# A change to a kernel

A Trainium2 kernel in raw Bass. Each change is traced through the code before it is run; then its result is given, and at the end why.

## The inputs

From the reference program:

~~~python
D_MODEL = 1024
BATCH = 1
SEQ = 1024
DEPTH = 1
HEAD_DIM = 64
GRID_W = 64
N_MEM = 256
NA_HEADS = 6
NA_WIN_ROWS = 8
NA_WIN_COLS = 16
ML_HEADS = 4
ML_CHUNK = 64
GDN_HEADS = 6
GDN_CHUNK = 64
CONV_K = 5
N_DIR = 2
XA_HEADS = 4
XA_HEAD_DIM = D_MODEL // XA_HEADS
D_FF = 4 * D_MODEL
NA_WIDTH = NA_HEADS * HEAD_DIM
ML_WIDTH = ML_HEADS * HEAD_DIM
GDN_WIDTH = GDN_HEADS * HEAD_DIM
D_MIX = NA_WIDTH + ML_WIDTH + GDN_WIDTH
EPS = 1e-6
IN_SIZES = (NA_WIDTH, NA_WIDTH, NA_WIDTH,
            ML_WIDTH, ML_WIDTH, ML_WIDTH, ML_WIDTH, N_DIR * ML_HEADS, N_DIR * ML_HEADS,
            GDN_WIDTH, GDN_WIDTH, GDN_WIDTH, GDN_WIDTH, N_DIR * GDN_HEADS, N_DIR * GDN_HEADS)
IN_OFFSETS = tuple(int(o) for o in np.cumsum(IN_SIZES)[:-1])
P_IN = int(sum(IN_SIZES))
CHUNK = 64
Q_BLOCK = 128
PLE_DIM = 256
FOX_HEADS = 8
FOX_HEAD_DIM = 64
FOX_WIDTH = FOX_HEADS * FOX_HEAD_DIM
RWKV_HEADS = 8
RWKV_HEAD_DIM = 64
RWKV_WIDTH = RWKV_HEADS * RWKV_HEAD_DIM
DECAY_LORA = 64
def setup_inputs(seed=0):
    out = dict(first_inputs(seed))
    for name, value in second_inputs(seed + 1).items():
        if name != "x":
            out[name + "_2"] = value
    return out
def setup_inputs(seed=0):
    import zlib
    import numpy as np
    out = dict(_drawn_inputs(seed))
    spreads = {}
    factors = {'na_rel_bias': 6.281,
     'ml_i_bias': 5.462,
     'norm_xa_w': 4.864,
     'norm_mem_w': 3.556,
     'k_k_2': 2.744,
     'gn_g_2': 4.445,
     'gn_b_2': 23.249,
     'g_ple_2': 200.0,
     'g_ffn_2': 3.393,
     'conv_b_2': 3.298,
     'p_2': 8.0,
     'w_ple_gate_2': 8.0,
     'w_ple_up_2': 8.0}
    for name, (base, spread) in spreads.items():
        noise = np.random.default_rng([zlib.crc32(name.encode()), seed]).standard_normal(out[name].shape)
        drawn = base * np.exp(spread * noise) if base else spread * noise
        out[name] = jnp.asarray(drawn.astype(out[name].dtype))
    for name, factor in factors.items():
        out[name] = (out[name] * factor).astype(out[name].dtype)
    return out
~~~

## The kernel

This version passes the check below. Parts that the changes do not touch are left out, as marked.

~~~python
import math
from contextlib import ExitStack
import numpy as np
import concourse.bass as bass
from concourse import mybir
F32 = mybir.dt.float32
F32R = mybir.dt.float32r
ALU = mybir.AluOpType
ACT = mybir.ActivationFunctionType
AX = mybir.AxisListType
T = 1024
LEVELS = [2, 4, 8, 16, 32]
def constants():
# ... lines 14 to 16 left out
    out, at, col = [], {}, 0
# ... lines 18 to 21 left out
        at[name] = (col, a.shape[1])
# ... lines 23 to 39 left out
    c0 = np.clip(c - 8, 0, 48)
    win = (np.arange(64)[None, :] >= c0[:, None]) & (np.arange(64)[None, :] < c0[:, None] + 16)
# ... lines 42 to 55 left out
def param_columns():
    at, col = {}, 0
    for n, w in PARAM_NAMES + [("gq", 1), ("gk", 1), ("gates", 5), ("gdn_a", 12), ("gdn_dt", 12)]:
        at[n] = col
        col += w
    return at, col
def weight_order():
    def cols(name, c0, n, r0=0, nk=8, w=256):
# ... lines 64 to 72 stand in the diff
    for g in range(17):
        if g < 16:
            yield from cols("w_ff1", 256 * g, 256)
        if g:
            yield from cols("w_ff2", 0, 1024, r0=256 * (g - 1), nk=2, w=1024)
    for c0, n in ((0, 1024), (1024, 512), (1536, 128), (1544, 1792), (3336, 2048)):
        yield from cols("w_in_2", c0, n)
# ... lines 80 to 82 left out
    yield from cols("w_out_2", 0, 1024)
    for g in range(12):
        if g < 11:
            yield from cols("w_up_2", 256 * g, 256)
            yield from cols("w_up_2", 2816 + 256 * g, 256)
        if g:
            yield from cols("w_down_2", 0, 1024, r0=256 * (g - 1), nk=2, w=1024)
# ... lines 90 to 95 left out
    def up(self):
        self.n += 1
        return self.sem, self.step
    def at(self, i):
        return self.sem, (self.base + i + 1) * self.step
    def last(self):
        return self.sem, self.n * self.step
class Banks:
# ... lines 104 to 106 left out
    def take(self, key, ring):
        at = self.spot.get(ring, 0)
        self.spot[ring] = at + 1
        b = ring[at % len(ring)]
        assert key not in self.of, key
        self.of[key] = (b, self.turn[b])
        self.turn[b] += 1
        return self.ps[:, b, :]
    def __getitem__(self, key):
        return self.ps[:, self.of[key][0], :]
    def pair(self, key):
        b = self.of[key][0]
        return self.ps[:, b:b + 2, :]
    def room(self, key):
        b, n = self.of[key]
        return self.free[b], n
    def fill(self, key):
        return self.full[self.of[key][0]], 1
    def filled(self, key):
        b, n = self.of[key]
        return self.full[b], n + 1
    def empty(self, key):
        return self.free[self.of[key][0]], 1
# ... lines 130 to 132 left out
class Tile:
    def __init__(self, key, j, nk, b, m, half, f, hf, a, first, last):
        self.key, self.seg, self.j, self.nk, self.b, self.m = key, key[0], j, nk, b, m
        self.half, self.f, self.hf, self.a, self.first, self.last = half, f, hf, a, first, last
# ... lines 137 to 165 left out
def program(nc, D, out, S):
    cat = constants()[1]
    pat, pn = param_columns()
    pe, ve, ac, po, sp = nc.tensor, nc.vector, nc.scalar, nc.gpsimd, nc.sync
    with ExitStack() as ctx:
# ... lines 171 to 174 left out
        def sig(name, step=1):
            n, of = over[step].pop() if over[step] else (0, sem(name))
            sigs.append(Sig(of, step))
            sigs[-1].n = sigs[-1].base = sigs[-1].covered = n
            return sigs[-1]
        def dma_sig(name):
            return sig(name, 16)
# ... lines 182 to 192 left out
        WR = [place(f"wraw{i}", 4152 + 2048 * i, 2048) for i in range(2)]
        WH = [place(f"whi{i}", 8248 + 2048 * i, 2048, F32R) for i in range(2)]
        WL = [place(f"wlo{i}", 12344 + 2048 * i, 2048, F32R) for i in range(2)]
# ... lines 196 to 209 left out
        def hp(k, n=8):
            return HH[:, k * T:(k + 1) * T], HH[:, (n + k) * T:(n + k + 1) * T]
# ... lines 212 to 220 left out
        def PC(name, k=0, p0=0, p1=128):
            return PB[p0:p1, pat[name] + k:pat[name] + k + 1]
# ... lines 223 to 231 left out
        bk = Banks(PS, [sem(f"bank_filled{b}") for b in range(8)], [sem(f"bank_emptied{b}") for b in range(8)])
        RING, SUM0, SUM1 = (0, 1, 2, 3, 4, 5), (6,), (7,)
        s_wld = [sem(f"weights_loaded{i}") for i in range(2)]
        s_whi, s_wlo = sem("weights_high_part"), sem("weights_low_part")
        vo, ao, go = sig("vector_own_step"), sig("scalar_own_step"), sig("pool_own_step")
# ... lines 237 to 239 left out
        sq, ss, sa = sig("squared"), sig("squares_summed"), sig("squares_added")
        rln, rst = sig("root_log"), sig("root_done")
        rn, rhi, rlo, rlop = sig("normed"), sig("normed_high"), sig("normed_low_vector"), sig("normed_low_pool")
        lhi, llo = sig("part_high"), sig("part_low")
        lp = [dma_sig(f"part_in{i}") for i in range(4)]
        def next_phase():
            for s in sigs:
                if s.step == 16 and s.covered < s.n:
                    sp.wait_ge(*s.last())
                    s.covered = s.n
            nc.all_engine_barrier()
            for s in sigs:
                s.base = s.n
            bk.of.clear()
        order = list(weight_order())
# ... lines 255 to 260 stand in the diff
            w_at[0] += 1
            return j
        def wview(t, j):
            nk, n = order[j][2], order[j][4]
            return t[j % 2][:, 0:nk * n].rearrange("p (k c) -> p k c", k=nk)
        def sp_load(e, upto):
            while loaded[0] < min(upto, len(order)):
                j = loaded[0]
                loaded[0] += 1
# ... lines 270 to 283 stand in the diff
        def ve_cut(e, upto):
            while cut_v[0] < min(upto, len(order)):
                j = cut_v[0]
                cut_v[0] += 1
                m = order[j][2] * order[j][4]
                e.wait_ge(s_whi, j + 1)
                e.tensor_tensor(WL[j % 2][:, 0:m], WR[j % 2][:, 0:m], WH[j % 2][:, 0:m].bitcast(F32),
                                ALU.subtract).then_inc(s_wlo, 1)
        def fm(seg, name, c0, cols, nk=8, r0=0, tok=T, wmax=256, mcols=None):
            half, tiles = min(512, tok), []
            for a in range(0, cols, wmax):
                n = min(wmax, cols - a)
                j = wtile(name, r0, nk, c0 + a, n)
                bs = range(0, mcols or n, 128)
                for b in bs:
                    for hf in range(tok // half):
                        f = (a + b) // 128
                        tiles.append(Tile((seg, f, hf), j, nk, b, min(128, n - b), half, f, hf, a,
                                          b == 0 and hf == 0, b == bs[-1] and hf == tok // half - 1))
            return tiles
        def tm(seg, name, c0, cols, rows, nk=8, wmax=256):
            tiles = []
            for a in range(0, cols, wmax):
                n = min(wmax, cols - a)
                j = wtile(name, 0, nk, c0 + a, n)
                for i in range(rows):
                    tiles.append(Tile((seg, i, a), j, nk, 0, n, n, i, 0, a, i == 0, i == rows - 1))
            return tiles
        def pe_fm(e, t, x, ready=None, ring=None):
            ps = bk.take(t.key, ring or RING)
            wh, wl = wview(WH, t.j), wview(WL, t.j)
            sl, c = slice(t.hf * t.half, (t.hf + 1) * t.half), slice(t.b, t.b + t.m)
            o = ps[0:t.m, 0:t.half]
            if t.first:
                e.wait_ge(s_wlo, t.j + 1)
            e.wait_ge(*bk.room(t.key))
            for k in range(t.nk):
                if ready:
                    e.wait_ge(*ready(k))
                xh, xl = x(k)
                e.matmul(o, wh[:, k, c], xh[:, sl], start=(k == 0), stop=False)
                e.matmul(o, wl[:, k, c], xh[:, sl], start=False, stop=False)
                m = e.matmul(o, wh[:, k, c], xl[:, sl], start=False, stop=(k == t.nk - 1))
            m.then_inc(*bk.fill(t.key))
            if t.last:
                wend[t.j] = bk.filled(t.key)
        def pe_tm(e, t, x, ready=None, ring=None):
            ps = bk.take(t.key, ring or RING)
            wh, wl = wview(WH, t.j), wview(WL, t.j)
            r, o = slice(t.f * 128, (t.f + 1) * 128), ps[:, 0:t.m]
            if t.first:
                e.wait_ge(s_wlo, t.j + 1)
            e.wait_ge(*bk.room(t.key))
            for k in range(t.nk):
                if ready:
                    e.wait_ge(*ready(k))
                xh, xl = x(k)
# ... lines 341 to 355 left out
        def ac_square(e, q, buf, src, s0, nbuf):
            if q >= nbuf:
                e.wait_ge(*ss.at(s0 + q - nbuf))
            e.activation(buf, src, ACT.Square).then_inc(*sq.up())
# ... lines 360 to 389 left out
        def low_done(k):
            return rlop.at(PK.index(k)) if k in PK else rlo.at(VK.index(k))
        def ve_norm_steps(e, gain, rstd, bufs, r0=1):
            for k in range(9):
                if k < 8:
                    b = bufs[k % len(bufs)]
                    if k == 0:
                        e.wait_ge(*rst.at(r0))
# ... lines 398 to 400 left out
                if k - 1 in VK:
                    e.wait_ge(*rhi.at(k - 1))
                    e.tensor_tensor(hp(k - 1)[1], bufs[(k - 1) % len(bufs)], hp(k - 1)[0].bitcast(F32), ALU.subtract).then_inc(*rlo.up())
                yield
        def ve_norm(e, gain, rstd, bufs, r0=1):
            for _ in ve_norm_steps(e, gain, rstd, bufs, r0):
                pass
        def ac_high_of(e, k, bufs, n0=0):
            e.wait_ge(*rn.at(n0 + k))
            e.activation(hp(k)[0], bufs[k % len(bufs)], ACT.Copy).then_inc(*rhi.up())
# ... lines 411 to 413 left out
        def po_low(e, bufs):
            for k in PK:
                e.wait_ge(*rhi.at(k))
                e.tensor_tensor(hp(k)[1], bufs[k % len(bufs)], hp(k)[0].bitcast(F32), ALU.subtract).then_inc(*rlop.up())
# ... lines 418 to 429 left out
        def a1():
# ... lines 431 to 434 left out
            acc = [AF[:, 4 * T + 3084 + j * T:4 * T + 3084 + (j + 1) * T] for j in range(2)]
            sgb = [AF[:, 6 * T + 3084 + j * T:6 * T + 3084 + (j + 1) * T] for j in range(2)]
            RING3, MLR = (0, 1, 2), (3, 4, 5, 6, 7)
            def mk(k):
                return AF[:, 7 * T + 256 * k:7 * T + 256 * (k + 1)]
            def mp(k):
# ... lines 441 to 456 stand in the diff
                return R(off, 2048, 0, 4).rearrange("p (d t) -> p d t", d=2)
            def col(q):
                return R(colT + 64 * q, 64).rearrange("p (d c h) -> p d c h", d=2, c=8)
            rI, rF, rS, rM = rows(OT), rows(qT), rows(TMP), rows(RM)
            aC, mC, smC = (col(q) for q in range(3))
            Mend, Mprev, fC, gC, wC = (col(q) for q in range(3, 8))
# ... lines 463 to 472 left out
            def stage(t):
                if t in memory:
                    n = memory.index(t) % 4
                    return ACC[n // 2][:, 256 * (n % 2):256 * (n % 2) + 256]
                return AF[:, 512 * (no[t.key] % 4):512 * (no[t.key] % 4 + 1)]
            def out_sig(t):
                return xkv_out[memory.index(t) % 4] if t in memory else s_o[no[t.key] % 4]
            def room(t):
                n = memory.index(t) if t in memory else no[t.key]
                return out_sig(t).at(n // 4 - 1)
            def goes(t):
                ps = bk[t.key]
                if t.seg == "ml_v":
                    return va(t.f)[:, :, 0:64], ps[:, 0:256].rearrange("p (h d) -> p h d", h=4)
                if t.seg == "ml_kt":
                    return R(kTM + t.f * 256, 256), ps[:, 0:256]
                if t.seg in kept:
                    off = {"ml_q": qT, "ml_k": kT, "ml_o": oG}[t.seg]
                    return R(off + t.f * T + t.hf * 512, 512), ps
                if t.seg in by_rows:
                    return stage(t)[:, 0:t.m], ps[:, 0:t.m]
                return stage(t)[0:t.m, 0:t.half], ps[0:t.m, 0:t.half]
            def evacuation_waits(e, t):
                e.wait_ge(*bk.filled(t.key))
                if t.seg == "ml_v":
                    e.wait_ge(*ml_ones.at(0))
                elif t.seg == "ml_q":
# ... lines 500 to 512 stand in the diff
                elif t.key in by_vector:
                    evacuation_waits(e, t)
                    e.tensor_copy(*goes(t)).then_inc(*bk.empty(t.key))
# ... lines 516 to 521 stand in the diff
                    e.activation(b, bk[t.key], ACT.Sigmoid).then_inc(*zsig.up())
                elif t.key not in by_vector:
                    evacuation_waits(e, t)
                    o, i = goes(t)
                    f = ACT.Sigmoid if t.seg == "ml_o" else ACT.Copy
                    e.activation(o, i, f, scale={"na_q": -0.125, "ml_q": 0.125}.get(t.seg, 1.0)).then_inc(*bk.empty(t.key))
                if t.seg in kept:
                    return
                o = out_sig(t)
# ... lines 531 to 539 stand in the diff
                    e.dma_start(S[t.seg][t.f * 128:t.f * 128 + t.m, t.hf * 512:(t.hf + 1) * 512],
                                b[0:t.m, :]).then_inc(*o.up())
# ... lines 542 to 548 stand in the diff
                yield from rest(4)
                e.wait_ge(*ml_in.at(1))
                for s in cout:
                    e.wait_ge(*s.last())
                e.activation(rS, rF, ACT.Abs).then_inc(*ao.up())
                yield
                e.wait_ge(*ao.last())
# ... lines 556 to 564 left out
            def ve_gates(e):
# ... lines 566 to 568 left out
                for d in range(2):
                    st = slice(None, None, -1) if d else slice(None)
# ... lines 571 to 601 left out
                for g in range(2):
                    s_ = slice(64 * g, 64 * g + 64)
# ... lines 604 to 624 left out
            def at(base, q, g, c):
                return R(base + q * T + c * 128, 128, 64 * g, 64 * g + 64)
            def chunk(d, i):
                return 7 - i if d else i
            def pe_unit(e, d, i):
                c, u = chunk(d, i), (d, i)
                tok = slice(c * 128, (c + 1) * 128)
# ... lines 632 to 772 left out
            def ve_heads(e):
# ... lines 774 to 782 left out
                for f, hf in turned:
# ... lines 784 to 786 left out
                    e.scalar_tensor_tensor(g, bk["ml_y", f, hf], PC("ml_norm_w", f), g, ALU.mult,
# ... lines 788 to 790 left out
            def ac_heads(e):
# ... lines 792 to 798 left out
                e.activation(ssum, ssum, ACT.Ln, bias=EPS, scale=1 / 64).then_inc(*ao.up())
                e.wait_ge(*ao.last())
                e.activation(ssum, ssum, ACT.Exp, scale=-0.5).then_inc(*mh_root.up())
                yield
                yield
                for f in range(2):
                    yield
# ... lines 806 to 811 stand in the diff
                    pe_sum(e, "mem", k, msq[k % 2], 0, 0, 256, 1)
                for n, t in enumerate(memory):
                    (pe_tm if t.seg in by_rows else pe_fm)(e, t, mp, llo.at if n == 0 else None)
                    if 1 <= n <= 4:
                        for q in range(4 * n - 4, 4 * n):
                            pe_sum(e, "rms", q, sqb[q % 4], 7, 8, 512, 2)
                for t in conved:
# ... lines 819 to 825 stand in the diff
                    yield from units(e, pe_unit)
                    yield from pe_heads(e)
                together(tiles(late), beside())
            def ve_a1(e):
                e.wait_ge(*s_const.at(1))
                for k in range(8):
                    if k == 0:
                        e.wait_ge(*rst.at(0))
                    e.scalar_tensor_tensor(mk(k), mk(k), PC("norm_mem_w", k), mrstd, ALU.mult, ALU.mult).then_inc(*rn.up())
                ve_cut(e, 1)
# ... lines 836 to 838 left out
                normed = ve_norm_steps(e, lambda k: PC("norm_mix_w", k), rstd, bufs, 2)
                for n, t in enumerate(memory):
# ... lines 841 to 845 left out
                for t in conved:
                    if t.first:
                        ve_cut(e, t.j + 2)
                    if t.hf == 1:
                        a, x, g = acc[t.f % 2], raw[t.f % 3], sgb[t.f % 2]
                        e.wait_ge(*bk.emptied((t.seg, t.f, 0)))
                        e.wait_ge(*bk.emptied(t.key))
                        e.tensor_scalar(a, x[:, 0:T], PC("gdn_conv_w", t.f), None, ALU.mult).then_inc(*vo.up())
                        for tap in range(1, 5):
                            e.wait_ge(*vo.last())
                            m = e.scalar_tensor_tensor(a, x[:, tap:tap + T], PC("gdn_conv_w", 9 * tap + t.f), a,
# ... lines 857 to 860 left out
                def tiles(part):
                    for t in part:
                        ve_evacuate(e, t)
                        yield
                together(tiles(early), ve_gates(e))
# ... lines 866 to 868 left out
                together(tiles(late), beside())
            def ac_a1(e):
                e.dma_start(AF[:, 7 * T:9 * T].rearrange("p (k t) -> p k t", k=8),
                            D["memT"].rearrange("(k p) t -> p k t", p=128)).then_inc(*s_mem.up())
                e.dma_start(CB[:, :], D["consts"]).then_inc(*s_const.up())
                e.dma_start(PB[:, :], D["params"]).then_inc(*s_const.up())
                xt = D["xT"].rearrange("(k p) t -> p k t", p=128)
# ... lines 876 to 882 left out
                ac_cut(e, 1)
# ... lines 884 to 886 left out
                for n, t in enumerate(memory):
# ... lines 888 to 892 left out
                    elif n == 4:
                        ac_root(e, "rms", rstd, 512, 2)
                    elif n < 13:
                        ac_high_of(e, n - 5, bufs, 8)
                for t in conved:
                    if t.first:
                        ac_cut(e, t.j + 2)
# ... lines 900 to 906 left out
                    if t.hf == 1:
# ... lines 908 to 912 left out
                        e.dma_start(S["gd_qkv"][t.f * 128:(t.f + 1) * 128, :], g).then_inc(*cout[t.f % 2].up())
                def tiles(part):
                    for t in part:
                        ac_evacuate(e, t)
                        yield
                together(tiles(early), ac_gates(e))
# ... lines 919 to 921 left out
                together(tiles(late), beside())
            def po_a1(e):
# ... lines 924 to 926 left out
                e.wait_ge(*bk.filled(memory[-1].key))
# ... lines 928 to 932 left out
            def sp_a1(e):
                sp_load(e, late[-1].j + 3)
            pe_a1(pe), ve_a1(ve), ac_a1(ac), po_a1(po), sp_a1(sp)
        projected = len(sigs)
        cacc, csig, csil, cpad = sig("conv_done"), sig("conv_sigmoid"), sig("conv_silu"), sig("conv_padded")
        zsig, cout, xkv_out = sig("z_sigmoid"), [dma_sig(f"conv_out{i}") for i in range(2)], [dma_sig(f"xkv_out{i}") for i in range(4)]
        ml_in, ml_ones, ml_log, ml_rows = dma_sig("ml_in"), sig("ml_ones"), sig("ml_log"), sig("ml_rows")
# ... lines 940 to 946 stand in the diff
        RING8 = (0, 1, 2, 3, 4, 5, 6, 7)
        HELD = (6, 7)
        def head_norm(tag, OT, nf, heads, TMPo, dst, gain, gate, turn, half):
            w = heads * 64
            sqr, ssum = R(TMPo, 8 * w), R(TMPo + 8 * w, 8 * heads)
            ov = v6(R(OT, 8 * w))
# ... lines 953 to 990 left out
        def pe_na(e):
            qT, kT, BI, PX, TB = (nab[n] for n in ("q", "k", "BI", "PX", "TB"))
            for p in range(3):
# ... lines 994 to 1002 left out
                for r in range(18):
                    u = 16 * p + r
                    if r < 16:
                        key, r0 = ("na_s", p, r), na_window(r)
# ... lines 1007 to 1028 left out
                    if r >= 2:
                        r2 = r - 2
                        key, r0 = ("na_y", p, r2 // 8), na_window(r2)
# ... lines 1032 to 1034 left out
                        if r2 == 0:
                            e.wait_ge(*na_v.at(2 * p + 1))
# ... lines 1037 to 1107 left out
        def sp_na(e):
            qT, kT, vT, vS, PX, YO = (nab[n] for n in ("q", "k", "v", "vs", "PX", "YO"))
            rel = D["rel"].tensor
            for p in range(3):
# ... lines 1112 to 1116 left out
                e.dma_start(R(qT, T), S["na_q"][p * 128:(p + 1) * 128, :]).then_inc(*na_q.up())
                e.dma_start(R(kT, T), S["na_k"][p * 128:(p + 1) * 128, :]).then_inc(*na_k.up())
                if p:
                    e.wait_ge(*bk.filled(("na_y", p - 1, 1)))
                for off, t0, n in ((vT, 0, 8), (vS, 64, 7)):
                    e.dma_start(R(off, 128 * n).rearrange("p (i c) -> p i c", i=n),
                                S["na_v"][t0:t0 + 128 * n, p * 128:(p + 1) * 128].rearrange("(i p) c -> p i c", p=128)).then_inc(*na_v.up())
                for h in range(2):
                    e.wait_ge(*bk.emptied(("na_y", p, h)))
                    e.dma_start(S["y"][p * 128:(p + 1) * 128, h * 512:(h + 1) * 512], R(YO, 512)).then_inc(*na_out.up())
        def gdn():
# ... lines 1128 to 1134 left out
            def ac_in(e):
                e.dma_start(R(QKV, 9 * T).rearrange("p (k t) -> p k t", k=9),
                            S["gd_qkv"].rearrange("(k p) t -> p k t", p=128)).then_inc(*gd_in.up())
                e.dma_start(R(X0, T, 0, 24), S["gd_g"]).then_inc(*gd_in.up())
# ... lines 1139 to 1159 left out
            def ve_gates(e):
# ... lines 1161 to 1180 left out
                for b in range(2):
                    src = g96[EGL + b].rearrange("p (i d q g) -> p i d q g", i=8, d=2, g=2)
                    for g in range(2):
                        p = slice(64 * g, 64 * g + 64)
                        e.tensor_copy(ESJ[p, b::2, 0, :], src[p, :, 0, :, g]).then_inc(*vo.up())
                        e.tensor_copy(ESJ[p, 1 - b::2, 1, :], src[p, ::-1, 1, :, g]).then_inc(*vo.up())
# ... lines 1187 to 1231 left out
            def ve_unit_rows(e):
                for f in range(6):
                    src = R(QKV + f * T, T)
                    e.wait_ge(*un_root.at(f))
                    e.tensor_tensor(src, src, un_rt[f % 2], ALU.mult).then_inc(*un_done.up())
# ... lines 1237 to 1289 left out
            def pe_prep(e, n):
# ... lines 1291 to 1305 left out
                for at, f in ((0, 0), (192, 3)):
                    for q in range(3):
                        for c in range(2):
                            for g in range(2):
                                def tok(f):
# ... lines 1311 to 1344 left out
            def ve_prep(e, n):
# ... lines 1346 to 1352 left out
                pair = bk.pair(("gd_kk", n))
                e.wait_ge(*bk.filled(("gd_kk", n)))
                e.wait_ge(*gd_mask[d].at(s))
                e.tensor_tensor(halves(M), pair[:, :, 0:192], halves(M), ALU.mult).then_inc(*vo.up())
                at = halves(R(ats[d][s % 2], 384))
                m_done = vo.last()
                e.tensor_tensor(at, pair[:, :, 192:384], at, ALU.mult).then_inc(*bk.empty(("gd_kk", n)))
# ... lines 1360 to 1381 left out
            def ac_prep(e, n):
# ... lines 1383 to 1390 left out
                first = ao.last()
                e.activation(D2, Ym, ACT.Relu, scale=-1.0).then_inc(*ao.up())
                e.wait_ge(*first)
# ... lines 1394 to 1405 left out
                e.activation(halves(R(wks[d][s % 2], 384)), bk.pair(("gd_w", n))[:, :, 0:192], ACT.Copy).then_inc(*bk.empty(("gd_w", n)))
                yield
            def po_prep(e, n):
# ... lines 1409 to 1413 left out
                first = go.last()
                e.tensor_tensor(D2, D2, m6("V64" if d else "U64"), ALU.mult).then_inc(*go.up())
                e.wait_ge(*first)
# ... lines 1417 to 1430 left out
            def pe_scan(e, s):
                for k in (2 * s, 2 * s + 1):
# ... lines 1433 to 1453 left out
                    U = R(Us[s % 2][b], 384)
# ... lines 1455 to 1475 left out
            def ve_scan(e, s):
                for k in (2 * s, 2 * s + 1):
                    b = k % 2
                    U, pair = halves(R(Us[s % 2][b], 384)), bk.pair(("gd_a", k))
# ... lines 1480 to 1483 left out
                    e.tensor_tensor(U, U, pair[:, :, 0:192], ALU.subtract).then_inc(*gd_sub.up())
# ... lines 1485 to 1491 left out
                    e.tensor_tensor(ST_, FADE_, bk.pair(("gd_k", k))[:, :, 0:192], ALU.add).then_inc(*bk.empty(("gd_k", k)))
# ... lines 1493 to 1536 left out
            ac.dma_start(R(Z, 3 * T).rearrange("p (k t) -> p k t", k=3),
                         S["gd_z"].rearrange("(k p) t -> p k t", p=128)).then_inc(*gd_in.up())
# ... lines 1539 to 1552 left out
        na_q, na_k, na_v, na_rel, na_out = (dma_sig(f"na_{n}") for n in ("q_in", "k_in", "v_in", "rel_in", "out"))
# ... lines 1554 to 1567 left out
        def a2():
# ... lines 1569 to 1583 left out
            def ac_out(e):
                ac_parts(e, S["y"], 8, hp, bufs)
                e.dma_start(xv, D["xT"].rearrange("(k p) t -> p k t", p=128)).then_inc(*x_back.up())
                e.dma_start(KM.rearrange("p (k t) -> p k t", k=8),
                            S["xk"].rearrange("(k p) t -> p k t", p=128)).then_inc(*kv_in.up())
                e.dma_start(VM.rearrange("p (k t) -> p k t", k=2),
                            S["xv"].rearrange("(k p) t -> p k t", p=128)).then_inc(*kv_in.up())
# ... lines 1591 to 1711 left out
            def ac_half(e, h, hf):
                yield from in_turn(ac_scores(e, h, hf, s) for s in range(2))
                for dv in range(2):
# ... lines 1715 to 1721 left out
                    e.dma_start(S["xo"][row:row + 128, hf * 512:(hf + 1) * 512], xob).then_inc(*xo_out.up())
# ... lines 1723 to 1751 left out
        def a3():
            bufs, rstd = [AF2[:, j * T:(j + 1) * T] for j in range(2)], AF2[:, 2 * T:3 * T]
            stage = [AF2[:, 512 * j:512 * (j + 1)] for j in range(4)]
# ... lines 1755 to 1782 left out
            def ve_a3(e):
# ... lines 1784 to 1799 left out
                for k in range(8):
                    if k == 0:
                        e.wait_ge(*rst.at(1))
                    e.scalar_tensor_tensor(xk(k), xk(k), PC("norm_out_w", k), rstd2, ALU.mult, ALU.mult).then_inc(*out_mul.up())
# ... lines 1804 to 1836 left out
        def a4():
# ... lines 1838 to 1841 left out
            first = fm("fox_qk", "w_in_2", 0, 1024) + tm("fox_v", "w_in_2", 1024, 512, 8) + fm("fox_f", "w_in_2", 1536, 128)
            shift, gates = fm("shift", "w_in_2", 1544, 1792), fm("gates", "w_in_2", 3336, 2048)
            lora = [(j, hf, g) for j in range(4) for hf in range(2) for g in range(2)]
            no = {t.key: i for i, t in enumerate(first)}
            no.update({("lora",) + u: len(first) + i for i, u in enumerate(lora)})
            no.update({t.key: len(first) + 16 + i for i, t in enumerate(gates)})
            def stage(key):
                return AF[:, 512 * (no[key] % 8):512 * (no[key] % 8 + 1)]
            def room(key):
                return s_o[no[key] % 8].at(no[key] // 8 - 1)
# ... lines 1852 to 1866 left out
            def ve_a4(e):
                ve_norm(e, lambda k: PC("g_mix_2", k), rstd, bufs, -1)
                e.wait_ge(*rlop.at(1))
                for t in first:
                    if t.first:
                        ve_cut(e, t.j + 2)
                    if no[t.key] % 2:
# ... lines 1874 to 1876 left out
                        e.tensor_copy(stage(t.key)[:, 0:n], bk[t.key][:, 0:n]).then_inc(*bk.empty(t.key))
                for t in shift:
# ... lines 1879 to 1893 left out
                    e.scalar_tensor_tensor(d, d, PC("mu_shift_2", t.f), raw[:, 1:T + 1], ALU.mult, ALU.add).then_inc(*sh_dif.up())
# ... lines 1895 to 1902 left out
            def ac_a4(e):
                e.dma_start(S["x_spill"].rearrange("(k p) t -> p k t", p=128), xv).then_inc(*x_spilled.up())
# ... lines 1905 to 1907 left out
                for t in first:
# ... lines 1909 to 1918 left out
                    if t.seg == "fox_v":
                        e.dma_start(S["fox_v"][t.f * 128:(t.f + 1) * 128, t.a:t.a + n], b).then_inc(*o.up())
# ... lines 1921 to 1924 left out
                for t in shift:
# ... lines 1926 to 1943 left out
                    e.dma_start(S["zr"][t.f * 128:(t.f + 1) * 128, :], d).then_inc(*dif_out[0 if t.f == 13 else t.f % 2].up())
                scaled = 0
                for u in lora:
# ... lines 1947 to 1950 left out
                    e.activation(stage(key), bk[key], ACT.Sigmoid, bias=PC(("w0_2", "a0_2")[g], j)).then_inc(*bk.empty(key))
# ... lines 1952 to 1957 left out
                    e.dma_start(S["rw_d"][row:row + 128, hf * 512:(hf + 1) * 512], stage(key)).then_inc(*s_o[no[key] % 8].up())
                for t in gates:
# ... lines 1960 to 1963 left out
                    e.activation(stage(t.key), bk[t.key], ACT.Sigmoid).then_inc(*bk.empty(t.key))
                    e.wait_ge(*bk.emptied(t.key))
                    e.dma_start(S["gates"][t.f * 128:(t.f + 1) * 128, t.hf * 512:(t.hf + 1) * 512],
                                stage(t.key)).then_inc(*s_o[no[t.key] % 8].up())
# ... lines 1968 to 1971 left out
            def sp_a4(e):
                e.dma_start(WU[0:64, :], D["w_decay_up_2"]).then_inc(*lora_in.up())
                e.dma_start(WU[64:128, :], D["w_aaa_up_2"]).then_inc(*lora_in.up())
# ... lines 1975 to 1993 left out
        def b2():
            cr, r1, r2 = (R(X0 + j * T, T, 0, 8) for j in range(3))
            at_ = [H0]
            def room(n):
                at_[0] += n
                assert at_[0] <= F0 + 12160
                return at_[0] - n
# ... lines 2001 to 2008 left out
            ac.dma_start(r1, S["fox_f"]).then_inc(*fx_f.up())
            ve.wait_ge(*fx_f.at(0))
            ve.tensor_scalar(r1, r1, PC("gates", 4, 0, 8), None, ALU.add).then_inc(*fx_bias.up())
# ... lines 2012 to 2022 left out
            sp.wait_ge(*fx_sum.at(0))
            sp.dma_start(S["fox_c"], cr).then_inc(*fx_c.up())
# ... lines 2025 to 2041 left out
            def chunks(qb):
                nk = (qb + 1) * 128
                return [(a, min(512, nk - a)) for a in range(0, nk, 512)]
            def by_vector(g, a):
# ... lines 2046 to 2119 left out
            def ac_block(e, p, qb):
                nk = (qb + 1) * 128
# ... lines 2122 to 2183 left out
            def ve_fox(e):
                for p in range(4):
                    yield from rest(FX_REST)
                    for w, (base, _, _) in enumerate(SIDES):
# ... lines 2188 to 2190 left out
                        src, rs = R(base, T), lgs[(22 * p + 2 * w + 1) % 4]
                        e.wait_ge(*fx_root.at(2 * p + w))
                        e.scalar_tensor_tensor(src, src, PC("gk") if w else neg_gain, rs, ALU.mult, ALU.mult).then_inc(*fx_normed.up())
# ... lines 2194 to 2250 left out
            def sp_fox(e):
                for p in range(4):
# ... lines 2253 to 2257 left out
                    e.dma_start(R(VF, T).rearrange("p (i c) -> p i c", i=8),
                                S["fox_v"][:, p * 128:(p + 1) * 128].rearrange("(i p) c -> p i c", p=128)).then_inc(*fx_v.up())
                    for g in range(2):
                        e.dma_start(R(NCB[g], T), S["fox_c"][2 * p + g:2 * p + g + 1, :].to_broadcast([128, T])).then_inc(*fx_nc.up())
                    yield from rest(FX_REST + 8)
                    for qh in range(2):
# ... lines 2264 to 2267 left out
                        e.dma_start(S["y2"][p * 128:(p + 1) * 128, qh * 512:(qh + 1) * 512], yo).then_inc(*fx_out.up())
# ... lines 2269 to 2277 left out
            ve.tensor_scalar(neg_gain, PC("gq"), -1.0, None, ALU.mult).then_inc(*vo.up())
            sp.dma_start(R(WG, 512), D["w_gate_up_2"]).then_inc(*rw_wg.up())
# ... lines 2280 to 2290 left out
            def landed(i):
# ... lines 2292 to 2326 left out
            def sp_load_unit(e, i):
# ... lines 2328 to 2330 left out
                tok, s = slice(i * 128, (i + 1) * 128), ins[i % 2]
                e.dma_start(R(s, 1536).rearrange("p (f t) -> p f t", f=12),
                            S["zr"][0:1536, tok].rearrange("(f p) t -> p f t", p=128)).then_inc(*rw_in[i % 2].up())
                e.dma_start(R(s + 1536, 1024).rearrange("p (f t) -> p f t", f=8),
                            S["rw_d"][:, tok].rearrange("(f p) t -> p f t", p=128)).then_inc(*rw_in[i % 2].up())
                if i >= 4:
                    e.wait_ge(*bk.filled(("rw_gate", i - 4)))
                e.dma_start(dgs[i % 4], S["zr"][1664:1792, tok]).then_inc(*rw_dg[i % 4].up())
# ... lines 2339 to 2342 left out
            def pe_pre(e, i):
# ... lines 2344 to 2354 left out
                for n, (src, _) in enumerate(turns(i)):
                    ps = bk.take(("rw_turn", i, n), ONE_BANK)
                    e.wait_ge(*(rw_al.at(i), landed(i), rw_kn.at(i), rw_bn.at(i))[n])
# ... lines 2358 to 2363 left out
            def ve_pre(e, i):
                Rt, Kt, Vt, lw, th_a = parts_of(i)
                yield from rest(RW_REST)
                e.wait_ge(*landed(i))
# ... lines 2368 to 2448 left out
            def po_pre(e, i):
                Rt, Kt, Vt, lw, th_a = parts_of(i)
                yield from rest(RW_REST)
                e.wait_ge(*landed(i))
# ... lines 2453 to 2541 left out
            def ve_in(e, i):
                pair = bk.pair(("rw_mb", i))
# ... lines 2544 to 2546 left out
                e.tensor_tensor(gq(R(M, 512)), split(pair, 0), m24("Vs"), ALU.mult).then_inc(*vo.up())
                m_done = vo.last()
                e.tensor_tensor(gq(R(Ba, 512)), split(pair, 256), m24("Us"), ALU.mult).then_inc(*bk.empty(("rw_mb", i)))
# ... lines 2550 to 2552 left out
                pair = bk.pair(("rw_qb", i))
# ... lines 2554 to 2556 left out
                e.tensor_tensor(gq(R(qbs[i % 2], 512)), split(pair, 0), m24("U64"), ALU.mult).then_inc(*vo.up())
                e.tensor_tensor(gq(R(Br, 512)), split(pair, 256), m24("U64"), ALU.mult).then_inc(*bk.empty(("rw_qb", i)))
# ... lines 2559 to 2663 left out
            def ve_scan(e, i):
                O, y = R(Os[i % 2], 512), ys[i % 2]
                for b in range(2):
                    h = (64 * b, 64 * b + 64)
                    u, o, pair = R(us[i % 2], 512, *h), R(Os[i % 2], 512, *h), bk.pair(("rw_a", i, b))[h[0]:h[1]]
# ... lines 2669 to 2672 left out
                    e.tensor_tensor(gq(u), gq(u), split(pair, 0), ALU.add).then_inc(*rw_sub.up())
                    e.tensor_tensor(qg(o), qg(o), split(pair, 256), ALU.add).then_inc(*bk.empty(("rw_a", i, b)))
# ... lines 2675 to 2764 left out
        def a5():
# ... lines 2766 to 2769 left out
            for f in range(0, 8, 2):
                js = [wtile(n, 0, 4, f * 128, 256) for n in ("w_o_fox_2", "w_o_rwkv_2")]
# ... lines 2772 to 2781 left out
            def ve_a5(e):
# ... lines 2783 to 2791 left out
                for k in range(8):
                    e.wait_ge(*lhi.at(8 + k))
                    e.tensor_tensor(hp(k)[1], xk(k), hp(k)[0].bitcast(F32), ALU.subtract).then_inc(*llo.up())
# ... lines 2795 to 2806 left out
            def ac_a5(e):
# ... lines 2808 to 2812 left out
                for k in range(8):
                    e.wait_ge(*merged.at(2 * k + 1))
                    e.activation(hp(k)[0], xk(k), ACT.Copy).then_inc(*lhi.up())
                e.wait_ge(*llo.at(15))
                e.dma_start(xv, S["x_spill"].rearrange("(k p) t -> p k t", p=128)).then_inc(*x_back.up())
# ... lines 2818 to 2821 left out
            def sp_a5(e):
                for n, t in enumerate(tiles):
# ... lines 2824 to 2829 left out
                    e.dma_start(gbs[n % 6], S["gates"][row:row + 128, t.hf * 512:(t.hf + 1) * 512]).then_inc(*g_in[n % 6].up())
# ... lines 2831 to 2835 left out
        def a6():
# ... lines 2837 to 2842 left out
            for g in range(12):
                if g < 11:
                    js = [wtile("w_up_2", 0, 8, 2816 * s + 256 * g, 256) for s in range(2)]
# ... lines 2846 to 2867 left out
            def ve_a6(e):
                ve_norm(e, lambda k: PC("g_ffn_2", k), rstd, bufs, -1)
                e.wait_ge(*rlop.at(1))
                for part, g in turns():
# ... lines 2872 to 2877 left out
                    for n, t in enumerate(up[g]):
# ... lines 2879 to 2890 left out
                        e.scalar_tensor_tensor(acc, raw[:, 1:513], PC("conv_w_2", 44 + j), acc, ALU.mult, ALU.add).then_inc(*vo.up())
                        e.wait_ge(*vo.last())
                        e.scalar_tensor_tensor(acc, raw[:, 0:512], PC("conv_w_2", j), acc, ALU.mult, ALU.add).then_inc(*cv_done.up())
# ... lines 2894 to 2934 left out
            pe_a6(pe), ve_a6(ve), ac_a6(ac), po_low(po, bufs), po_added_squares(po, sqb), sp_load(sp, down[-1][-1].j + 3)
        a6()
        next_phase()
        ple_done, x_out = sig("ple_added"), dma_sig("x_out")
        def a7():
# ... lines 2940 to 2944 left out
            for f in range(0, 8, 2):
                js = [wtile("w_ple_gate_2", 0, 8, f * 128, 256), wtile("w_ple_up_2", 0, 2, f * 128, 256)]
                for s, j in enumerate(js):
                    for ff in range(2):
                        for hf in range(2):
                            tiles.append(Tile(("ple", s, f + ff, hf), j, (8, 2)[s], ff * 128, 128, 512, f + ff, hf, s,
                                              ff + hf == 0, ff + hf == 2))
            def pe_a7(e):
                e.wait_ge(*llo.at(1))
                for n, t in enumerate(tiles):
                    pe_fm(e, t, pp if t.a else hp, low_done if n == 0 else None)
            def ve_a7(e):
                ve_parts(e, 2, pp, bufs)
                e.wait_ge(*llo.at(1))
                ve_norm(e, lambda k: PC("g_ple_2", k), rstd, bufs, -1)
                for n, t in enumerate(tiles):
                    if t.first:
                        ve_cut(e, t.j + 2)
# ... lines 2963 to 2969 left out
            def ac_a7(e):
                ac_parts(e, D["pT"], 2, pp, bufs)
# ... lines 2972 to 2974 left out
                for n, t in enumerate(tiles):
                    if t.first:
                        ac_cut(e, t.j + 2)
# ... lines 2978 to 2982 left out
                    elif t.hf:
                        e.wait_ge(*ple_done.at(2 * t.f + t.hf))
                        e.dma_start(out[t.f * 128:(t.f + 1) * 128, :], xk(t.f)).then_inc(*x_out.up())
            pe_a7(pe), ve_a7(ve), ac_a7(ac), po_low(po, bufs), sp_load(sp, len(order))
        a7()
        for s in sigs:
# ... lines 2989 to 2995 stand in the diff
           ("y", [1024, T]), ("xo", [1024, T]), ("x_spill", [1024, T]), ("fox_qk", [1024, T]), ("fox_v", [T, 512]),
           ("fox_f", [8, T]), ("fox_c", [8, T]), ("zr", [1792, T]), ("rw_d", [1024, T]), ("gates", [2048, T]), ("y2", [1024, T])]
DIRECT = ["w_in", "w_out", "w_xq", "w_xkv", "w_xo", "w_ff1", "w_ff2", "w_in_2", "w_decay_up_2", "w_aaa_up_2",
          "w_gate_up_2", "w_o_fox_2", "w_o_rwkv_2", "w_out_2", "w_up_2", "w_down_2", "w_ple_gate_2", "w_ple_up_2"]
def layout(z):
    def turned(a):
# ... lines 3002 to 3009 left out
    at, n = param_columns()
# ... lines 3011 to 3013 left out
    for name, key in (("gq", "g_qnorm_2"), ("gk", "g_knorm_2")):
        p[:, at[name]] = np.concatenate([z[key][0], z[key][0]])
    g = at["gates"]
# ... lines 3017 to 3037 left out
~~~

## The check

Each version is built for the chip and then run in the instruction-level simulator with its race detector on. The run must end, and the outputs must be finite and agree with the reference within bounds. A version can fail by a data race, a semaphore race, a deadlock, NaN or inf, wrong values, a read of memory that it has not written, or a refusal by the build. The simulator fills memory that was never written with NaN and refuses most reads of bytes that still belong to an earlier tile.

## Change 1, to the kernel above

~~~diff
--- before.py
+++ after.py
@@ -64,9 +64,13 @@
         for a in range(0, n, w):
             yield name, r0, nk, c0 + a, min(w, n - a)
     yield from cols("w_xkv", 0, 2048)
-    for c0, n in ((2192, 1152), (2176, 140), (3728, 24), (1408, 256), (1664, 256), (1152, 256), (1408, 256),
-                  (0, 384), (384, 384), (1920, 256), (768, 384), (3344, 384)):
+    yield from cols("w_in", 2192, 1152)
+    yield "w_in", 0, 8, (2176, 3728), 56
+    for c0, n in ((1408, 256), (1664, 256), (1152, 256), (1408, 256), (0, 384), (384, 384), (1920, 256)):
         yield from cols("w_in", c0, n)
+    yield "w_in", 0, 4, 768, 384
+    yield "w_in", 512, 4, 768, 384
+    yield from cols("w_in", 3344, 384)
     yield from cols("w_out", 0, 1024)
     yield from cols("w_xq", 0, 1024)
     yield from cols("w_xo", 0, 1024)
@@ -255,6 +259,7 @@
         wend = {}
         w_at = [0]
         loaded, cut_a, cut_v = [0], [0], [0]
+        landed = [0, 0]
         def wtile(name, r0, nk, c0, n):
             j = w_at[0]
             assert order[j] == (name, r0, nk, c0, n), (order[j], name, r0, nk, c0, n)
@@ -270,14 +275,17 @@
                 name, r0, nk, c0, n = order[j]
                 if j >= 2:
                     e.wait_ge(s_wlo, j - 1)
-                src = D[name][r0:r0 + 128 * nk, c0:c0 + n].rearrange("(k p) c -> p k c", p=128)
-                e.dma_start(wview(WR, j), src).then_inc(s_wld[j % 2], 16)
+                parts = ((c0[0], 0, 32), (c0[1], 32, n - 32)) if isinstance(c0, tuple) else ((c0, 0, n),)
+                for c, to, m in parts:
+                    src = D[name][r0:r0 + 128 * nk, c:c + m].rearrange("(k p) c -> p k c", p=128)
+                    e.dma_start(wview(WR, j)[:, :, to:to + m], src).then_inc(s_wld[j % 2], 16)
+                landed[j % 2] += 16 * len(parts)
         def ac_cut(e, upto):
             while cut_a[0] < min(upto, len(order)):
                 j = cut_a[0]
                 cut_a[0] += 1
                 m = order[j][2] * order[j][4]
-                e.wait_ge(s_wld[j % 2], 16 * (j // 2 + 1))
+                e.wait_ge(s_wld[j % 2], 16 * sum(2 if isinstance(o[3], tuple) else 1 for o in order[j % 2:j + 1:2]))
                 if j >= 2:
                     e.wait_ge(*wend[j - 2])
                 e.activation(WH[j % 2][:, 0:m], WR[j % 2][:, 0:m], ACT.Copy).then_inc(s_whi, 1)
@@ -441,16 +449,20 @@
                 return MH[:, 2048 + k * 256:2048 + (k + 1) * 256], MH[:, k * 256:(k + 1) * 256]
             memory = fm("xk", "w_xkv", 0, 1024, tok=256) + tm("xv", "w_xkv", 1024, 1024, 2)
             conved = fm("gd_qkv", "w_in", 2192, 1152)
-            early = fm("ml_if", "w_in", 2176, 140, mcols=128) + fm("gd_g", "w_in", 3728, 24) + tm("ml_kt", "w_in", 1408, 256, 8)
+            j = wtile("w_in", 0, 8, (2176, 3728), 56)
+            early = [Tile(("gates", 0, hf), j, 8, 0, 56, 512, 0, hf, 0, hf == 0, hf == 1) for hf in range(2)]
+            early += tm("ml_kt", "w_in", 1408, 256, 8)
             early += tm("ml_v", "w_in", 1664, 256, 8) + fm("ml_q", "w_in", 1152, 256) + fm("ml_k", "w_in", 1408, 256)
             late = fm("na_q", "w_in", 0, 384) + fm("na_k", "w_in", 384, 384) + fm("ml_o", "w_in", 1920, 256)
-            late += tm("na_v", "w_in", 768, 384, 8) + fm("gd_z", "w_in", 3344, 384)
+            js = [wtile("w_in", 512 * b, 4, 768, 384) for b in range(2)]
+            late += [Tile(("na_v", i, 0), js[0], 8, 0, 384, 384, i, 0, 0, i == 0, i == 7) for i in range(8)]
+            late += fm("gd_z", "w_in", 3344, 384)
             by_rows = ("na_v", "ml_kt", "ml_v", "xv")
             kept = ("ml_kt", "ml_v", "ml_q", "ml_k", "ml_o")
             staged = [t for t in early + late if t.seg not in kept]
             no = {t.key: i for i, t in enumerate(staged)}
             by_vector = {t.key for i, t in enumerate(memory + early + late) if i % 2 and t.seg not in ("na_q", "ml_q", "ml_o")}
-            by_vector |= {t.key for t in staged if t.seg in ("ml_if", "gd_z")}
+            by_vector |= {t.key for t in staged if t.seg in ("gates", "gd_z")}
             kTM, qT, kT, RM, oG = X0, X0 + 2 * T, X0 + 4 * T, X0 + 6 * T, F0 + 2 * T
             vA, OT, colT, TMP = F0 + 4 * T, F0 + 4 * T + 2080, F0 + 4 * T + 4128, F0 + 4 * T + 4932
             def rows(off):
@@ -500,13 +512,17 @@
                     e.wait_ge(*ml_rows.at(0))
                 elif t.seg not in kept:
                     e.wait_ge(*room(t))
+                    if t not in memory and no[t.key] in (4, 5):
+                        e.wait_ge(*gd_g_out[no[t.key] - 4].at(0))
             def ve_evacuate(e, t):
                 if t.first:
                     ve_cut(e, t.j + 2)
-                if t.seg == "ml_if":
+                if t.seg == "na_v" and t.last:
+                    ve_cut(e, t.j + 3)
+                if t.seg == "gates":
                     evacuation_waits(e, t)
-                    e.tensor_scalar(stage(t)[0:16, :], bk[t.key][0:16, :], PC("gates", 0, 0, 16), None,
-                                    ALU.add).then_inc(*bk.empty(t.key))
+                    e.tensor_scalar(stage(t)[0:16, :], bk[t.key][0:16, :], PC("gates", 0, 0, 16), None, ALU.add).then_inc(*vo.up())
+                    e.tensor_copy(stage(t)[32:56, :], bk[t.key][32:56, :]).then_inc(*bk.empty(t.key))
                 elif t.seg == "gd_z":
                     e.wait_ge(*zsig.at(no[t.key] - no["gd_z", 0, 0]))
                     e.tensor_tensor(stage(t), bk[t.key], stage(t), ALU.mult).then_inc(*bk.empty(t.key))
@@ -516,6 +532,8 @@
             def ac_evacuate(e, t):
                 if t.first:
                     ac_cut(e, t.j + 2)
+                if t.seg == "na_v" and t.last:
+                    ac_cut(e, t.j + 3)
                 b = None if t.seg in kept else stage(t)
                 if t.seg == "gd_z":
                     evacuation_waits(e, t)
@@ -531,9 +549,10 @@
                 e.wait_ge(*bk.emptied(t.key))
                 if t.seg in by_rows:
                     e.dma_start(S[t.seg][t.f * 128:(t.f + 1) * 128, t.a:t.a + t.m], b[:, 0:t.m]).then_inc(*o.up())
-                elif t.seg == "ml_if":
-                    rows_ = S["ml_if"].rearrange("a d h t -> (a d h) t")
-                    e.dma_start(rows_[:, t.hf * 512:(t.hf + 1) * 512], b[0:16, :]).then_inc(*o.up())
+                elif t.seg == "gates":
+                    rows_, tok = S["ml_if"].rearrange("a d h t -> (a d h) t"), slice(t.hf * 512, (t.hf + 1) * 512)
+                    e.dma_start(rows_[:, tok], b[0:16, :]).then_inc(*o.up())
+                    e.dma_start(S["gd_g"][:, tok], b[32:56, :]).then_inc(*gd_g_out[t.hf].up())
                 elif t.seg == "xk":
                     e.dma_start(S["xk"][t.f * 128:(t.f + 1) * 128, :], b[:, 0:256]).then_inc(*o.up())
                 else:
@@ -542,7 +561,7 @@
             def ac_gates(e):
                 yield from rest(5)
                 for hf in range(2):
-                    n = no["ml_if", 0, hf]
+                    n = no["gates", 0, hf]
                     e.wait_ge(*s_o[n % 4].at(n // 4))
                 for j, r in enumerate((rI, rF)):
                     e.dma_start(r, S["ml_if"][j].rearrange("d h t -> h d t")).then_inc(*ml_in.up())
@@ -806,6 +825,30 @@
                     for hf in range(2):
                         e.wait_ge(*bk.emptied(("ml_y", f, hf)))
                     e.dma_start(S["y"][384 + f * 128:512 + f * 128, :], R(oG + f * T, T)).then_inc(*mh_out.up())
+            def pe_na_v(e, pair):
+                for t in pair:
+                    bk.take(t.key, RING3)
+                for b in range(2):
+                    j = pair[0].j + b
+                    wh, wl = wview(WH, j), wview(WL, j)
+                    if pair[0].first:
+                        e.wait_ge(s_wlo, j + 1)
+                    for t in pair:
+                        if b == 0:
+                            e.wait_ge(*bk.room(t.key))
+                        r, o = slice(t.f * 128, (t.f + 1) * 128), bk[t.key][:, 0:384]
+                        for k in range(4):
+                            xh, xl = hp(4 * b + k)
+                            e.matmul(o, xh[:, r], wh[:, k, :], start=(b + k == 0), stop=False)
+                            e.matmul(o, xl[:, r], wh[:, k, :], start=False, stop=False)
+                            m = e.matmul(o, xh[:, r], wl[:, k, :], start=False, stop=(b == 1 and k == 3))
+                        if b:
+                            m.then_inc(*bk.fill(t.key))
+                        elif t.last:
+                            m.then_inc(*nv_half.up())
+                            wend[j] = nv_half.at(0)
+                if pair[1].last:
+                    wend[pair[0].j + 1] = bk.filled(pair[1].key)
             def pe_a1(e):
                 e.wait_ge(*s_const.at(1))
                 for k in range(8):
@@ -819,7 +862,10 @@
                     pe_fm(e, t, hp, low_done if t is conved[0] else None)
                 def tiles(part):
                     for t in part:
-                        (pe_tm if t.seg in by_rows else pe_fm)(e, t, hp, None, RING3)
+                        if t.seg != "na_v":
+                            (pe_tm if t.seg in by_rows else pe_fm)(e, t, hp, None, RING3)
+                        elif t.f % 2 == 0:
+                            pe_na_v(e, part[part.index(t):][:2])
                         yield
                 together(tiles(early), pe_gates(e))
                 def beside():
@@ -940,7 +986,7 @@
         ml_exps, ml_coef, mlo = sig("ml_exponents"), sig("ml_coefficients"), sig("ml_output")
         mlx, mlm, mlw, mlab = ([sig(f"ml_{n}{d}") for d in range(2)] for n in ("exp", "masked", "weighted_v", "abs"))
         mh_sq, mh_sum, mh_root, mh_done = (sig(f"ml_heads_{n}") for n in ("squared", "summed", "root", "normed"))
-        mh_out = dma_sig("ml_heads_out")
+        mh_out, gd_g_out, nv_half = dma_sig("ml_heads_out"), [dma_sig(f"gd_g_out{i}") for i in range(2)], sig("na_v_first_half")
         a1()
         next_phase()
         stage_over(projected)
@@ -2989,7 +3035,7 @@
             if s.step == 16 and s.covered < s.n:
                 sp.wait_ge(*s.last())
         for i in range(2):
-            sp.wait_ge(s_wld[i], 16 * ((loaded[0] + 1 - i) // 2))
+            sp.wait_ge(s_wld[i], landed[i])
 SCRATCH = [("na_q", [384, T]), ("na_k", [384, T]), ("na_v", [T, 384]), ("ml_q", [256, T]), ("ml_k", [256, T]),
            ("ml_kt", [T, 256]), ("ml_v", [T, 256]), ("ml_o", [256, T]), ("ml_if", [2, 2, 4, T]),
            ("gd_qkv", [1152, T]), ("gd_z", [384, T]), ("gd_g", [24, T]), ("xk", [1024, 256]), ("xv", [256, 1024]),
~~~

### Trace

1. Hunks in order.
- `weight_order`: a 56-column gate tile with `c0=(2176, 3728)` replaces the 140- and 24-column tiles. `na_v` becomes two row halves of 4×384.
- `landed`, `sp_load`, `ac_cut`: a tuple tile takes two DMAs on `s_wld[j % 2]`.
- Tile lists: `gates` has two tiles and `na_v` has eight.
- Evacuation: one `gates` path, new waits for `no` 4 and 5, extra cuts at the last `na_v` tile.
- DMA out: `gd_g` goes on `gd_g_out`.
- `ac_gates`: its key is renamed.
- `pe_na_v`: tiles in pairs on RING3, with `nv_half`.
- Three new signals, and a final wait on `landed`.

2. Does the order match the `wtile` calls? The memory tiles are j=0..7 and conved takes 1152 as 5 tiles, j=8..12. Gates is j=13. ml_kt, ml_v, ml_q, ml_k are 14..17. na_q is 18,19, na_k is 20,21, ml_o is 22. The `na_v` halves are 23 (r0=0) and 24 (r0=512), and gd_z is 25,26. The yields come in the same order with the same tuples, so the assertion holds. Later tiles shift by one, and every printed buffer choice uses `j % 2`.

3. Sizes and columns. The gate tile is 8×56=448 and a half is 4×384=1536, both under 2048. `IN_SIZES` puts the ML gates at 2176..2192 and the GDN gates at 3728..3752. Part one loads 32 columns to 0..32 and part two loads n−32=24 to 32..56. All 448 are written before the cut. Rows 0..16 and 32..56 of the product are the wanted gates; 16..32 are never read out.

4. Do the load counts work? Tile 13 is odd. `ac_cut` sums `order[1:14:2]`: 1,3,5,7,9,11 give one each and 13 gives two, so it waits for 128. Six earlier odd loads give 96 and the two parts bring 128. Could another DMA fill the count? Load 15 waits `s_wlo` ≥ 14, which follows the cut of 13. The wait takes the full total of both parts, as the Trainium skill's DMA page asks (only the full count means landed). Tile 15 then waits 144. At the end `landed[i]` holds the same totals.

5. Does `landed` clash with `def landed(i)`? That definition is indented inside a nested function, so it is local there; `sp_load` sees the list of `program`.

6. Gates on PE. `pe_fm` writes `ps[0:56, 0:512]` with weights `wh[:, k, 0:56]`; one bank, one start. The vector engine reads PSUM partitions 0..16 and 32..56; the starts are 0 and 32, with one PSUM input each, and the output is fp32 in SBUF. `PC("gates", 0, 0, 16)` matches the 16 partitions.

7. Is the DMA of `b[0:16, :]` ordered after `tensor_scalar`? That write increments `vo`, while ScalarE waits `bk.emptied`, raised by the following `tensor_copy`. The Trainium skill's VectorE page says an instruction whose output or input starts in another quadrant than the last one is held until all earlier vector instructions have finished. The copy starts in quadrant 1 and the scalar op in quadrant 0, so the copy's completion follows the first write. The copy reads nothing the first wrote. The bank is also released only after both reads.

8. Extra `vo` increments: `vo.last()` is an absolute count in vector program order, so interleaving with `ve_gates` only raises later waits to earlier instructions of the same queue. No printed line waits on `vo.at`.

9. Stage slots. `no`: gates 0,1; na_q 2..7; na_k 8..13; na_v 14..21; gd_z 22..27. Slot 0 is reused by `no` 4 and slot 1 by 5, both na_q. `room` gives `s_o[0].at(0)`, the ml_if DMA, and the new line waits `gd_g_out[0].at(0)`. So both reads of the slot end before it is overwritten. For `no` 8, `s_o[0].at(1)` comes from `no` 4; one increment per tile per slot. `memory` tiles are guarded before `no[...]`. The na_v slot is 384 of 512 wide.

10. Gate consumers. `ac_gates` waits `s_o[0].at(0)` and `s_o[1].at(0)`. ScalarE issues those DMAs at early steps 0 and 1, and `rest(5)` puts the wait later if it counts turns; `together` is left out. `gd_g` is read in a later phase; `next_phase` makes sp wait every 16-step signal with `covered < n`, which includes `gd_g_out`.

11. Early has 26 tiles instead of 28. ml_q starts at step 18 instead of 20, and ScalarE waits `ml_rows.at(0)` there. Can the gate chain still reach it? The producers' lines are left out. VectorE can go past ml_q, whose tiles it does not evacuate, until its first ml_k tile. Nothing printed shows a producer so late; an open margin.

12. `pe_na_v`, first pair (0,1). Both keys are taken, giving two different banks of three. b=0: `s_wlo` ≥ 24, room of each bank, k=0..3 for tile 0 with start only at k=0, then tile 1. b=1: `s_wlo` ≥ 25, hp(4..7), stop at k=3, fill. Two open groups lie in different banks, so `first_mm` of one does not clear the other. r0=512 is rows of k=4..7, matching `hp(4 * b + k)`. The three products are hi·hi, lo·hi, hi·lo; output is [128, 384].

13. Who cuts tile 24? ScalarE at tile 0 runs `ac_cut(25)`, ahead of its evacuation, waiting `wend[22]`, the last ml_o fill, emitted by PE earlier. VectorE does likewise, as `t.first` stands outside `by_vector`. PE waits on these engines at its own step, not an earlier one. They depend only on beside work of earlier steps there, so no cycle appears on the printed lines.

14. Middle pair (2,3): room of tile 3's bank needs tile 0 evacuated, of tile 2's the last ml_o tile. Tile 0 was filled by the previous pair. Pair (4,5) needs 1 and 2. Each take has one fill and one empty.

15. Last pair (6,7). Tile 7 at b=0 raises `nv_half`, so `wend[23]=nv_half.at(0)`; `wend[24]` is tile 7 filled. ScalarE at tile 7 runs `ac_cut(26)`, cutting 25 into buffer 1 after `wend[23]`; PE completes matmuls in order, so every read of half 0 is past. gd_z first then cuts 26 after `wend[24]`. PE needs `s_wlo` ≥ 26 for gd_z, supplied at tile 7. PE never needs tile 7 evacuated before finishing the pair, so no cycle.

16. Does `tiles` emit each pair once? Even f calls with `part[index:][:2]`, odd f only yields. `t.last` is true only at i=7, the second of its pair. The DMA writes `na_v` rows 128f, columns 0..384, covering the scratch that the attention reads.

17. Three more semaphores: the total comes from left-out `sig` uses and cannot be formed; `over` returns them after `stage_over`.

18. Weighing. No certain fault was met. The riskiest new access is the overwrite of `WH`/`WL` for half 0 by tile 25, closed by `wend[j] = nv_half.at(0)`; the stage reuse is closed by the `gd_g_out` wait. What remains is a possible deadlock from shifted interleaving in the hidden generators. The forecast is a pass.

Verdict before the run: it passes the check (chance of passing: 83 in 100).

### Result

The version passed the check. It also gave the right result on a Trainium2 chip.

## Why change 1 passed

A near version failed with a semaphore race:

~~~text
SemaphoreRace: Activation (I-4182) waits for semaphore $183 gd_g_out >= 16, which can be met by Activation (I-4095) (incremented it to 16) and also by Activation (I-4098) (incremented it to 32): on hardware the wait may pass after either.
~~~

From that version to this one:

~~~diff
--- before.py
+++ after.py
@@ -514,5 +514,5 @@
                     e.wait_ge(*room(t))
                     if t not in memory and no[t.key] in (4, 5):
-                        e.wait_ge(*gd_g_out.at(no[t.key] - 4))
+                        e.wait_ge(*gd_g_out[no[t.key] - 4].at(0))
             def ve_evacuate(e, t):
                 if t.first:
@@ -553,5 +553,5 @@
                     rows_, tok = S["ml_if"].rearrange("a d h t -> (a d h) t"), slice(t.hf * 512, (t.hf + 1) * 512)
                     e.dma_start(rows_[:, tok], b[0:16, :]).then_inc(*o.up())
-                    e.dma_start(S["gd_g"][:, tok], b[32:56, :]).then_inc(*gd_g_out.up())
+                    e.dma_start(S["gd_g"][:, tok], b[32:56, :]).then_inc(*gd_g_out[t.hf].up())
                 elif t.seg == "xk":
                     e.dma_start(S["xk"][t.f * 128:(t.f + 1) * 128, :], b[:, 0:256]).then_inc(*o.up())
@@ -987,5 +987,5 @@
         mlx, mlm, mlw, mlab = ([sig(f"ml_{n}{d}") for d in range(2)] for n in ("exp", "masked", "weighted_v", "abs"))
         mh_sq, mh_sum, mh_root, mh_done = (sig(f"ml_heads_{n}") for n in ("squared", "summed", "root", "normed"))
-        mh_out, gd_g_out, nv_half = dma_sig("ml_heads_out"), dma_sig("gd_g_out"), sig("na_v_first_half")
+        mh_out, gd_g_out, nv_half = dma_sig("ml_heads_out"), [dma_sig(f"gd_g_out{i}") for i in range(2)], sig("na_v_first_half")
         a1()
         next_phase()
~~~

The easiest place to break was the reuse of the staging slots that the merged gate tile now reads with two DMAs. `stage(t)` gives `gates` tiles 0 and 1 slots 0 and 1, and `na_q` tiles with `no` 4 and 5 overwrite them. `room(t)` covers only the `ml_if` DMA on `s_o`. The `gd_g` DMA of `b[32:56, :]` needs its own wait, `e.wait_ge(*gd_g_out[no[t.key] - 4].at(0))`.

It is sound because each half has its own semaphore: only one DMA raises it in this phase, so the awaited count means that DMA is complete.

In the near version both halves incremented one `gd_g_out`. The message says the wait for 16 by I-4182 can be met by I-4095 (to 16) and also by I-4098 (to 32). Those are likely the two `gd_g` DMAs, and I-4182 the wait for `no` 4. The rule comes from the message and from the Trainium skill's DMA page: with two DMAs in flight on one semaphore, engine completions of the second can fill the count of the first, so a wait for the first one's count alone does not show that it is complete; the page asks for one semaphore per in-flight slot. That wait alone would then not show that the first DMA has finished reading the slot. The message reports the wait, not an overwrite of the slot; wrong data on a chip from it is not run.

The trace in hindsight. The forecast was right. Step 9 decided it: it pairs slots 0 and 1 with `no` 4 and 5 and closes them with the `gd_g_out` waits. It does not say why two semaphores are needed; step 4 applies the full-count rule only to the weight loads, where both parts are waited for together. Step 11 left the `ml_rows` margin open, step 10 left `together` and step 17 the semaphore total; the pass settles the first and last for this build, since it ended and was not refused. Steps 10, 11 and 17 rested on left-out lines. Step 18 ranks the `WH`/`WL` overwrite above the stage reuse, though the near version's fault lay in the latter.

To carry over. When a change adds a second DMA that reads a reused staging slot, check that the overwriting wait covers that DMA too, and that a wait for one of several DMAs in flight uses a semaphore which no other of them increments, unless that increment is ordered after the wait or after the increments that the wait counts.
